# A change to a kernel

A Trainium2 kernel in Tile for eight cores. Each change is traced through the code before it is run; then its result is given, and at the end why.

## The inputs

From the reference program:

~~~python
D_MODEL = 1024
BATCH = 1
SEQ = 256
DEPTH = 2
GRID_W = 64
CTX_LEN = 256
N_EVEN = (DEPTH + 1) // 2
N_ODD = DEPTH // 2
EPS = 1e-6
A_CH = D_MODEL // 2
CONV_K = 31
B_CH = D_MODEL // 2
B_HEADS = 8
B_HD = B_CH // B_HEADS
CHUNK = 128
IN_E = 2 * A_CH + 2 * B_CH
QK_NOPE = 128
QK_ROPE = 64
V_HD = 128
MLA_HEADS = D_MODEL // V_HD
Q_RANK = 384
KV_RANK = 256
IN_O = Q_RANK + KV_RANK + QK_ROPE
ROPE_AXIS = QK_ROPE // 2
ROPE_FREQS = ROPE_AXIS // 2
ROPE_BASE = 10000.0
Q_BLOCK = 128
ATTN_SCALE = (QK_NOPE + QK_ROPE) ** -0.5
D_FF = 2816
N_EXPERTS = 8
TOP_K = 2
D_EXPERT = 3584
kernel_name = 'hybrid_conv_gmlp_mla_moe_dit'
_drawn_inputs = setup_float32
def setup_float32(seed: int = 0) -> dict:
    key = jax.random.key(0)
    ks = iter(jax.random.split(key, 64))
    def nrm(shape, s=1.0):
        return jax.random.normal(next(ks), shape, jnp.float32) * s
    def gain(shape):
        return 1.0 + nrm(shape, 0.02)
    D = D_MODEL
    return {
        'x': nrm((BATCH, SEQ, D)),
        'c': nrm((BATCH, D)),
        'ctx': nrm((BATCH, CTX_LEN, D)),
        'c_ctx': nrm((D,)),
        'w_ada': nrm((DEPTH, D, 6 * D), 0.5 * D ** -0.5),
        'b_ada': nrm((DEPTH, 6 * D), 0.02),
        'norm_g': gain((DEPTH, 2, D)),
        'e_w_in': nrm((N_EVEN, D, IN_E), D ** -0.5),
        'e_conv_w': nrm((N_EVEN, CONV_K, A_CH), CONV_K ** -0.5),
        'e_conv_b': nrm((N_EVEN, A_CH), 0.02),
        'e_ln_a_g': gain((N_EVEN, A_CH)),
        'e_ln_a_b': nrm((N_EVEN, A_CH), 0.02),
        'e_ln_v_g': gain((N_EVEN, B_CH)),
        'e_ln_v_b': nrm((N_EVEN, B_CH), 0.02),
        'e_w_s': nrm((N_EVEN, B_HEADS, CHUNK, CHUNK), CHUNK ** -0.5),
        'e_b_s': gain((N_EVEN, B_HEADS, CHUNK)),
        'e_w_out': nrm((N_EVEN, A_CH + B_CH, D), (A_CH + B_CH) ** -0.5),
        'e_ffn_w1': nrm((N_EVEN, D, D_FF), D ** -0.5),
        'e_ffn_w3': nrm((N_EVEN, D, D_FF), D ** -0.5),
        'e_ffn_w2': nrm((N_EVEN, D_FF, D), D_FF ** -0.5),
        'o_w_in': nrm((N_ODD, D, IN_O), D ** -0.5),
        'o_g_q': gain((N_ODD, Q_RANK)),
        'o_g_kv': gain((N_ODD, KV_RANK)),
        'o_w_uq': nrm((N_ODD, Q_RANK, MLA_HEADS * (QK_NOPE + QK_ROPE)), Q_RANK ** -0.5),
        'o_w_ukv': nrm((N_ODD, KV_RANK, MLA_HEADS * (QK_NOPE + V_HD)), KV_RANK ** -0.5),
        'o_w_o': nrm((N_ODD, MLA_HEADS * V_HD, D), (MLA_HEADS * V_HD) ** -0.5),
        'o_router': nrm((N_ODD, D, N_EXPERTS), D ** -0.5),
        'o_exp_w1': nrm((N_ODD, N_EXPERTS, D, D_EXPERT), D ** -0.5),
        'o_exp_w3': nrm((N_ODD, N_EXPERTS, D, D_EXPERT), D ** -0.5),
        'o_exp_w2': nrm((N_ODD, N_EXPERTS, D_EXPERT, D), D_EXPERT ** -0.5),
        'final_g': gain((D,)),
    }
def setup_float32(seed=0):
    import zlib
    import numpy as np
    out = dict(_drawn_inputs(seed))
    spreads = {}
    factors = {'ctx': 2.992,
     'norm_g': 3.029,
     'e_conv_b': 8.0,
     'e_ln_a_g': 22.596,
     'e_ln_a_b': 25.029,
     'e_ln_v_g': 8.0,
     'e_ln_v_b': 8.0,
     'e_b_s': 8.0,
     'o_g_q': 8.0,
     'o_g_kv': 8.0,
     'final_g': 19.71}
    for name, (base, spread) in spreads.items():
        noise = np.random.default_rng([zlib.crc32(name.encode()), seed]).standard_normal(out[name].shape)
        drawn = base * np.exp(spread * noise) if base else spread * noise
        out[name] = __import__('jax').numpy.asarray(drawn.astype(out[name].dtype))
    for name, factor in factors.items():
        out[name] = (out[name] * factor).astype(out[name].dtype)
    return out
def setup_inputs():
    return {k: jnp.asarray(v).astype(jnp.bfloat16) for k, v in setup_float32(0).items()}
~~~

## The kernel

This version passes the check below. Parts that the changes do not touch are left out, as marked.

~~~python
import numpy as np
import ml_dtypes
import concourse.bass as bass
from concourse import mybir
from concourse.dve_ops import TENSOR_MUL_SAT
FP = mybir.dt.float32
BF = mybir.dt.bfloat16
F16 = mybir.dt.float16
I32 = mybir.dt.int32
U32 = mybir.dt.uint32
A = mybir.AluOpType
AF = mybir.ActivationFunctionType
AX = mybir.AxisListType.X
EPS = 1e-6
ALL8 = ("core_a", "core_b", "hbm")
def input_shard_spec():
    s = {}
    s["x"] = (None, ALL8, None)
    s["ctx"] = (None, ALL8, None)
    s["c"] = (None, ALL8)
    s["c_ctx"] = (ALL8,)
    s["w_ada"] = (None, ALL8, None)
# ... lines 23 to 34 left out
    s["final_g"] = (ALL8,)
    return s
def _consts():
    p = np.arange(128)
# ... lines 39 to 53 left out
    C = np.cos(ang)
    S = np.sin(ang)
# ... lines 56 to 60 left out
    kt = np.zeros((8, 64, 128), np.float32)
    kt[:, :, 0:64] = 1.0
    kt[:, 0:32, 0:64] = Cf.reshape(8, 32, 64)
    kt[:, 0:32, 64:128] = Sg.reshape(8, 32, 64)
    return bf[:, :768].astype(ml_dtypes.bfloat16), f[:, :512].copy(), kt.reshape(512, 128)
def kernel(tc, ins, outs, dbg=None):
    with tc.sbuf_pool(name="com", bufs=1) as com, tc.sbuf_pool(name="sm", bufs=1) as sm, \
            tc.sbuf_pool(name="X", bufs=1) as X:
        _body(tc, ins, outs, com, sm, X, dbg)
def _body(tc, ins, outs, com, sm, X, dbg):
    pp_c = tc.psum_pool(name="ps", bufs=8)
    pp = pp_c.__enter__()
    nc = tc.nc
    V, S, T, G, Q = nc.vector, nc.scalar, nc.tensor, nc.gpsimd, nc.sync
    if dbg is None:
        dbg = lambda n, ap: None
    pid = nc.partition_id()
    PS = lambda shape, dt=FP: pp.tile(shape, dt, name="b", tag="b")
    eps_t = sm.tile([128, 1], FP, name="eps_t")
    V.memset(eps_t[:], EPS)
    def table(f):
        dmy = sm.tile([128, 1], FP, name="dmy", tag="dmy", bufs=1)
        S.activation(dmy[:], eps_t[:], f)
    def rsqrt_a(src, scale, n, tag, then=None, bias=True):
        q_ = sm.tile([128, n], FP, name=f"rs_y{tag}")
        y = sm.tile([128, n], FP, name=f"rs_w{tag}")
        S.activation(q_[:], src, AF.Sqrt, scale=scale, bias=eps_t[:] if bias else 0.0)
        if then is not None:
            table(then)
        V.reciprocal(y[:], q_[:])
        return y
    def warm(n):
        ps = PS([128, 512])
        for _ in range(n):
            T.matmul(ps[:], idh[:], iot[:], start=True, stop=True)
    hist = []
    gates = []
    def gate(inst):
        gates[:] = [inst]
    flight = [1300000]
    def bulk(out, in_):
        dd = Q.dma_start(out=out, in_=in_)
        if gates:
            g = gates.pop()
            tc.add_manual_dep(dd.ins, g.ins.name,
                              mybir.DependencyInfo(mybir.DependencyClass.Sync, mybir.DependencyReason.DATA), reason="bulk gate")
        n = 2
        for x in out.shape:
            n *= x
        left = flight[0] - n
        for h, hn in reversed(hist):
            left -= hn
            if left < 0:
                tc.add_manual_dep(dd.ins, h.ins.name,
                                  mybir.DependencyInfo(mybir.DependencyClass.Sync, mybir.DependencyReason.DATA), reason="bulk depth")
                break
        hist.append((dd, n))
        return dd
    XS = (0, 43008, 86016)
    XW = 129024
    rE0 = com.tile([128, 8, 32], FP, name="rE0")
    rE1 = com.tile([128, 8, 64], FP, name="rE1")
    rE1b = com.tile([128, 8, 64], FP, name="rE1b")
    rSt = com.tile([128, 8, 8], FP, name="rSt")
    HT = com.tile([128, 8, 512], F16, name="HT")
    HT2 = HT
    recA = com.tile([128, 8, 32], F16, name="recA")
    L = com.tile([128, 8, 64], F16, name="L")
    recF = com.tile([128, 4, 1024], F16, name="recF")
    recL = com.tile([128, 8, 288], F16, name="recL")
    recX = com.tile([128, 2, 128], FP, name="recX")
    RT = com.tile([128, 2, 18], FP, name="RT")
    recY = recF[:].bitcast(BF).rearrange("p b c -> p (b c)").rearrange("p (R f) -> p R f", R=8)
    H = HT[:].rearrange("p R f -> p (R f)")[:, 0:2048].rearrange("p (a c) -> p a c", a=2)
    rZ = com.tile([128, 8, 2], FP, name="rZ")
    GRP = [list(range(8))]
    xT = sm.tile([128, 512], BF, name="xT")
    cT = sm.tile([128, 2], BF, name="cT")
    wada = X.tile([128, 2, 6144], BF, name="wada", offset=XS[1])
    wa_src = ins["w_ada"].rearrange("l p n -> p l n")
    cbf_d, cf_d, kt_d = _consts()
    cb_t = nc.inline_tensor(cbf_d, name="cbf")
    cf_t = nc.inline_tensor(cf_d, name="cff")
    kt_t = nc.inline_tensor(kt_d, name="ckt")
    cb = sm.tile([128, 768], BF, name="cb")
    cf = sm.tile([128, 512], FP, name="cf")
    ktab = sm.tile([128, 128], FP, name="ktab")
    prow = X.tile([128, 128], BF, name="prow", offset=XW + 13440)
    mrow = X.tile([48, 128], BF, name="mrow", offset=XW + 13952)
    ex = {}
    def load_expert(e, s, part=None):
        base = XS[s] + (e % 2) * 22528
        if e % 2 == 0:
            o13, o2 = base, base + 14336
        else:
            o13, o2 = base + 6144, base
        if e not in ex:
            ex[e] = [X.tile([128, 8, 2, 448], BF, name=f"ex13_{e}", offset=o13), None, None]
        if part not in (1, "w2", "t"):
            w13 = ex[e][0]
            for i in {"a": (0, 1), "b": (2, 3), "a0": (0,), "a1": (1,)}.get(part, (0, 1, 2, 3)):
                hf, j = divmod(i, 2)
                for n in (("o_exp_w1", "o_exp_w3")[j],):
                    bulk(w13[:, hf * 4:hf * 4 + 4, j ^ (e % 2), :],
                         ins[n][0, e, hf * 512:hf * 512 + 512, :].rearrange("(k p) c -> p k c", p=128))
        if part == "t":
            bulk(ex[e][1][:, 2], ins["o_exp_w2"][0, e, 256:384, :])
        if part in (None, 1, "w2"):
            wt = ex[("t", e // 2)] if e % 2 else X.tile([128, 1024], BF, name=f"ext{e}", offset=XS[s] + 20480)
            ex[("t", e // 2)] = wt
            w2 = X.tile([128, 3, 1024], BF, name=f"ex2_{e}", offset=o2)
# ... lines 172 to 178 left out
    owin = X.tile([128, 8, 704], BF, name="owin", offset=XW)
    wuq = X.tile([128, 3, 192], BF, name="wuq", offset=XW + 11264)
    wukv = X.tile([128, 2, 256], BF, name="wukv", offset=XW + 12416)
    grow = sm.tile([5, 128], BF, name="grow")
    iot = sm.tile([128, 512], F16, name="iot")
    apad_ = X.tile([128, 288], F16, name="apad", offset=XW + 19456)
    apad = apad_
    engines_all = {mybir.EngineType.PE, mybir.EngineType.Activation, mybir.EngineType.DVE, mybir.EngineType.Pool, mybir.EngineType.SP}
    with tc.collective(replica_groups=GRP, sems=19,
                       shared_outs=[t[:] for t in (rE0, rE1, rE1b, rSt, HT, recA, L, recF, recL, recX, RT, rZ)]) as cc, \
            tc.manual_schedule(engines=engines_all):
        sems = list(cc.sems)
        def send(dsts, srcs, pat):
            s = sems.pop(0)
            n = 0
            for d, m in zip(dsts, srcs):
                n += cc.remote_dma_broadcast_einops(d, m, remote_sem=s, **pat)
            return lambda: cc.wait_inc(s, n, acquire=list(dsts))
        AGP = dict(repeat="R p f -> S p R f")
        A2A = dict(rearrange="R p S f -> S p R f")
        AGT = dict(repeat="R (a i) c -> S (R i) a c", sizes=dict(a=2, i=16))
        Q.dma_start(out=cT[:, 0:1], in_=ins["c"][0:1, :].rearrange("o p -> p o"))
        S.dma_start(out=cT[:, 1:2], in_=ins["c_ctx"][:].rearrange("(p o) -> p o", o=1))
        Q.dma_start(out=wada[:, 0, 0:1024], in_=wa_src[:, 0, 0:1024])
        S.dma_start(out=xT[0:32, :], in_=ins["x"][0, :, 0:512])
        G.dma_start(out=prow[0:96, :], in_=ins["b_ada"].rearrange("l (v p) -> (l v) p", p=128))
        Q.dma_start(out=wada[:, 0, 1024:2048], in_=wa_src[:, 0, 1024:2048])
        S.dma_start(out=xT[64:96, :], in_=ins["x"][0, :, 512:1024])
        G.dma_start(out=prow[96:128, :], in_=ins["norm_g"].rearrange("l n (k p) -> (l n k) p", p=128))
        G.dma_start(out=mrow[0:31, 0:64], in_=ins["e_conv_w"][0])
        G.dma_start(out=mrow[31:32, 0:64], in_=ins["e_conv_b"][:, :])
        G.dma_start(out=mrow[32:40, 0:64], in_=ins["e_ln_a_g"].rearrange("o (R c) -> (o R) c", c=64))
        G.dma_start(out=mrow[40:48, 0:64], in_=ins["e_ln_a_b"].rearrange("o (R c) -> (o R) c", c=64))
# ... lines 212 to 216 left out
        idh = sm.tile([128, 128], F16, name="idh")
        identf, J64 = cf[:, 0:128], cf[:, 128:256]
        win = X.tile([128, 8, 4, 64], BF, name="win", offset=XS[1] + 24576)
        wsr = X.tile([128, 128], BF, name="wsr", offset=XW + 13696)
        lvg = sm.tile([128, 2, 64], BF, name="lvg")
        bsb = sm.tile([128, 128], BF, name="bsb")
# ... lines 223 to 226 left out
        scT = sm.tile([128, 2], F16, name="scT")
        S.activation(scT[:], cT[:], AF.Silu)
        V.memset(apad_[:], 0.0)
        def ada_tiles(ps, c0, l, vs, w):
            for v in vs:
                for k in range(8):
                    T.matmul(ps[:, c0:c0 + w], wada[:, l, (v * 8 + k) * 128:(v * 8 + k + 1) * 128], scT[:, 0:w], start=True, stop=True)
                    c0 += w
        pa = PS([128, 32])
        ada_tiles(pa, 0, 0, (0, 1), 2)
        sE0 = sm.tile([128, 32], FP, name="sE0")
        V.tensor_copy(sE0[:], pa[:])
        w_E0 = send([rE0[:]], [sE0[:]], AGP)
        V.tensor_copy(idh[:], ident)
        pt = PS([128, 1024], BF)
        T.transpose(pt[:, 0:128], prow[:], ident)
        parT = sm.tile([128, 128], FP, name="parT")
# ... lines 244 to 249 left out
        def mod_tables(tag, sh, sc, l, vs, n):
            t0 = sm.tile([128, 8, 2], FP, name=f"mt{tag}")
            Gm = sm.tile([128, 4, 2, 2], FP, name=f"mg{tag}")
            Sh = sm.tile([128, 4, 2, 2], FP, name=f"ms{tag}")
            V.tensor_tensor(t0[:], sc, bc2(bada1[:, l, vs[1], :]), op=A.add)
            V.tensor_tensor(kg(Gm[:]), gk(t0[:]), gk(bc2(ng[:, l, n, :])), op=A.mult)
            V.tensor_tensor(kg(Sh[:]), gk(sh), gk(bc2(bada[:, l, vs[0], :])), op=A.add)
            return Gm, Sh
        b1_ = sm.tile([128, 96], FP, name="bada1")
        V.tensor_scalar_add(b1_[:], parT[:, 0:96], 1.0)
        bada1 = b1_[:].rearrange("p (l v k) -> p l v k", l=2, v=6)
        def rstd_of(xin, tag, then=None):
            junk = X.tile([128, 512], BF, name=f"junk{tag}", offset=XW + 14336)
            ss = sm.tile([128, 2], FP, name=f"ss{tag}")
            n = 1 if tag == "n0" else 2
            w = 512 // n
            for h in range(n):
                S.activation(junk[:, h * w:h * w + w], xin[:, h * w:h * w + w], AF.Square, accum_out=ss[:, h:h + 1])
            if tag == "n0":
                table(AF.Sqrt)
            p1 = PS([128, 1])
            for h in range(n):
                T.matmul(p1[:], J64, ss[:, h:h + 1], start=(h == 0), stop=(h == n - 1))
            return rsqrt_a(p1[:], -2.0, 1, tag, then)
        def resid(x, tm, ps, gt, prev):
            hs = [slice(h * 256, h * 256 + 256) for h in range(2)]
            for cs in hs:
                V.tensor_tensor(tm[:, cs], ps[:, cs], gt[:, cs], op=A.mult)
            for cs in hs:
                V.tensor_tensor(x[:, cs], tm[:, cs], prev[:, cs], op=A.add)
        def norm_pre(xin, tag):
            rs = rstd_of(xin, tag)
            xn = X.tile([128, 512], F16, name=f"xn{tag}", offset=XW + 15360)
            pt = PS([128, 1024], F16)
            pt_ = PS([128, 1024], F16)
            V.tensor_scalar_mul(xn[:, 0:256], xin[:, 0:256], rs[:])
            S.activation(xn[:, 256:512], xin[:, 256:512], AF.Copy, scale=rs[:])
            for kk in range(4):
                T.transpose((pt if kk < 3 else pt_)[:, kk * 128:kk * 128 + 128], xn[:, kk * 128:kk * 128 + 128], idh[:])
            return pt, pt_
        last_pay = []
        def norm_mod(pt, tag, Gm, Sh, halves=1, after=None):
            hm = X.tile([128, 512], FP, name=f"hm{tag}", offset=XW + 16384)
            pay = X.tile([128, 512], F16, name=f"pay{tag}", offset=XW + 18432)
            pt, pt_ = pt
            fl = lambda t: t[:].rearrange("p kk g w -> p (kk g w)")
            for t in range(12, 16):
                S.activation(pay[:, t * 32:t * 32 + 32], pt_[:, t * 32:t * 32 + 32], AF.Identity,
                             scale=fl(Gm)[:, t:t + 1], bias=fl(Sh)[:, t:t + 1])
            for h in range(halves):
                n = (8, 4)[h] if halves == 2 else 12
                b32 = lambda t, h: fl(t)[:, h * 8:h * 8 + n].unsqueeze(2).broadcast_to([128, n, 32])
                v3 = lambda ap, h: ap[:, h * 256:h * 256 + n * 32].rearrange("p (t l) -> p t l", l=32)
                V.tensor_tensor(v3(hm[:], h), v3(pt[:, 0:512], h), b32(Gm, h), op=A.mult)
                last_pay[:] = [V.tensor_tensor(v3(pay[:], h), v3(hm[:], h), b32(Sh, h), op=A.add)]
                if after:
                    after(h, pay)
            return pay
        ptx = norm_pre(xT[:], "n0")
        w_E0()
        ada0 = sm.tile([128, 2, 8, 2], FP, name="ada0")
        V.tensor_reduce(ada0[:].rearrange("p v k w -> p (v k w)"), rE0[:].rearrange("p R t -> p t R"), axis=AX, op=A.add)
        Gm0, Sh0 = mod_tables("0", ada0[:, 0], ada0[:, 1], 0, (0, 1), 0)
        w_HT = []
        norm_mod(ptx, "n0", Gm0, Sh0, 2, lambda h, pay: w_HT.append(
            send([HT[:, :, h * 256:h * 256 + 256]], [pay[:, h * 256:h * 256 + 256]], AGP)))
        dbg("HT", HT)
        G.dma_start(out=lvg[:, 0, :], in_=ins["e_ln_v_g"][0:1, :].broadcast_to([128, 64]))
        G.dma_start(out=lvg[:, 1, :], in_=ins["e_ln_v_b"][0:1, :].broadcast_to([128, 64]))
        G.dma_start(out=bsb[:], in_=ins["e_b_s"][0, 0:1, :].broadcast_to([128, 128]))
# ... lines 320 to 323 left out
        mp = sm.tile([128, 48], FP, name="mp")
        V.tensor_copy(mp[:], pt[:, 0:48])
        pe1 = PS([128, 128])
        diag = X.tile([128, 31, 128], BF, name="diag", offset=XS[1] + 28672)
        mph = sm.tile([128, 32], FP, name="mph")
        V.tensor_scalar_mul(mph[:, 0:31], mp[:, 0:31], 0.5)
        def diags(k0, k1):
            for k in range(k0, k1):
                V.tensor_scalar_mul(diag[:, k, :], ident, mph[:, k:k + 1])
# ... lines 333 to 336 left out
        wout = X.tile([128, 8, 1024], BF, name="wout", offset=XS[2])
        def load_wout(hh, q):
            bulk(wout[q * 64:q * 64 + 64, hh * 4:hh * 4 + 4, :],
                 ins["e_w_out"][0, q * 512 + hh * 256:q * 512 + hh * 256 + 256, :].rearrange("(R c) n -> c R n", c=64))
        for hh, q in ((0, 0), (0, 1), (1, 0)):
            load_wout(hh, q)
        sE1 = sm.tile([128, 128], FP, name="sE1")
# ... lines 344 to 346 left out
        def chan(q):
            ps = PS([128, 256])
            for k in range(8):
                for w in range(2):
                    T.matmul(ps[w * 64:w * 64 + 64, :].rearrange("p (R l) -> p R l", R=8), win[:, k, q, :],
                             HTv[:, k % 4, k // 4, w], start=(k == 0), stop=(k == 7))
            return ps
        psv = PS([128, 4, 64])
        for w in range(2):
# ... lines 356 to 362 left out
        gv = X.tile([128, 4, 64], FP, name="gv", offset=XW + 20544)
        gv2 = X.tile([128, 4, 64], FP, name="gv2", offset=XW + 21568)
        S.activation(gv[:], psv[:], AF.Gelu_apprx_tanh)
        psg = chan(1)
        th = X.tile([128, 256], FP, name="th", offset=XW + 16384)
        S.activation(th[:], psg[:], AF.Tanh, scale=0.5)
        st = sm.tile([128, 8], FP, name="st")
        V.tensor_tensor(gv2[:], gv[:], gv[:], op=A.mult)
        V.tensor_reduce(st[:, 0:4], gv[:], axis=AX, op=A.add)
        V.tensor_reduce(st[:, 4:8], gv2[:], axis=AX, op=A.add)
        wsT = sm.tile([128, 128], BF, name="wsT")
        V.tensor_copy(wsT[:], pt2[:, 0:128])
        diags(13, 16)
        w_St = send([rSt[:]], [st[:]], AGP)
        psa = chan(0)
        V.scalar_tensor_tensor(apad[:, 15:271], th[:], 1.0, psa[:], op0=A.add, op1=A.mult)
        diags(16, 31)
        psu = chan(2)
        gu = X.tile([128, 256], F16, name="gu", offset=XW + 22592)
        S.activation(gu[:], psu[:], AF.Gelu_apprx_tanh)
        table(AF.Sqrt)
        psc = PS([128, 256])
        for k in range(31):
            T.matmul(psc[:], diag[:, k, :], apad[:, k:k + 256], start=(k == 0), stop=(k == 30))
        w_St()
        sst = sm.tile([128, 8], FP, name="sst")
        V.tensor_reduce(sst[:], rSt[:].rearrange("p R t -> p t R"), axis=AX, op=A.add)
        V.tensor_scalar_mul(sst[:], sst[:], 1.0 / 512)
        m2 = sm.tile([128, 4], FP, name="m2v")
        V.tensor_tensor(m2[:], sst[:, 0:4], sst[:, 0:4], op=A.mult)
        V.tensor_tensor(m2[:], sst[:, 4:8], m2[:], op=A.subtract)
        rvq = sm.tile([128, 4], FP, name="rvq")
        S.activation(rvq[:], m2[:], AF.Sqrt, bias=eps_t[:])
        bc4 = lambda ap: ap.unsqueeze(2).broadcast_to([128, 4, 64])
        lb = lambda i: lvg[:, i:i + 1, :].broadcast_to([128, 4, 64])
        vh = X.tile([128, 4, 64], F16, name="vh", offset=XW + 23616)
# ... lines 399 to 401 left out
        V.tensor_tensor(gv[:], gv[:], lb(0), op=A.mult)
        V.tensor_tensor(vh[:], gv[:], lb(1), op=A.add)
        ada_tiles(pe1, 0, 0, (2, 3, 4, 5), 2)
        pss = PS([128, 2, 128])
# ... lines 406 to 408 left out
        bo = X.tile([128, 8, 32], F16, name="bo", offset=XW + 24128)
        V.tensor_tensor(gv2[:].rearrange("p a c -> p (a c)").rearrange("p (a c) -> p a c", a=2), pss[:],
                        bsb[:].unsqueeze(1).broadcast_to([128, 2, 128]), op=A.add)
        V.tensor_tensor(bo[:].rearrange("p S l -> p (S l)"), gv2[:].rearrange("p a c -> p (a c)"), gu[:], op=A.mult)
        ac = X.tile([128, 8, 32], F16, name="ac", offset=XW + 23104)
        gate(S.activation(ac[:].rearrange("p S l -> p (S l)"), psc[:], AF.Identity, bias=mp[:, 31:32]))
        load_wout(1, 1)
        wf1 = X.tile([128, 8, 352], BF, name="wf1", offset=XS[2] + 16384)
        wf3 = X.tile([128, 8, 352], BF, name="wf3", offset=XS[2] + 22016)
        wf2 = X.tile([128, 3, 1024], BF, name="wf2", offset=XS[2] + 27648)
# ... lines 419 to 424 left out
        S.copy(sE1[:, 0:64], pe1[:, 0:64])
        w_A = send([recA[:]], [ac[:]], A2A)
        w_E1a = send([rE1[:]], [sE1[:, 0:64]], AGP)
        w_bo = send([L[64:128, :, 0:32], L[64:128, :, 32:64]], [bo[0:64], bo[64:128]], A2A)
        ada1 = sm.tile([128, 128], FP, name="ada1")
        aL0 = ada1[:, 0:64].rearrange("p (v k w) -> p v k w", v=4, w=2)
        aL1 = ada1[:, 64:96].rearrange("p (v k w) -> p v k w", v=2, w=2)
        aL1x = ada1[:, 96:128].rearrange("p (v k) -> p v k", v=4)
        def row_prep(tag, cols, V=V):
            hi = sm.tile([128, 8, 2], BF, name=f"rbh{tag}")
            lo = sm.tile([128, 8, 2], BF, name=f"rbl{tag}")
            V.tensor_copy(hi[:], cols)
            V.tensor_tensor(lo[:], cols, hi[:], op=A.subtract)
            return lambda: row_exp(tag, hi, lo)
        def row_exp(tag, hi, lo):
            exps = []
            for i, h in enumerate((hi, lo)):
                ex_ = (rE1b if tag == "d" else rE1)[:].rearrange("p R t -> p (R t)").bitcast(BF)[:, i * 512:i * 512 + 512].rearrange("p (t l) -> p t l", l=32)
                nc.vector.tensor_copy(ex_, h[:].rearrange("p k w -> p (k w)").unsqueeze(2).broadcast_to([128, 16, 32]))
                exps.append(ex_)
            return exps
        def row_bcast(tag, exps):
            ps = PS([128, 512])
            for k in range(8):
                g, kk = k // 4, k % 4
                for i in range(2):
                    T.matmul(ps[g * 64:g * 64 + 64, kk * 128:kk * 128 + 128], exps[i][:, 2 * k:2 * k + 2, :], ident,
                             start=(i == 0), stop=(i == 1))
            return lambda: row_copy(tag, ps)
        def row_copy(tag, ps):
            out = sm.tile([128, 512], FP, name=f"rb{tag}", tag="rbout", bufs=3)
            S.copy(out[:], ps[:])
            return out
        def cols2(tag, src, bias, V=V):
            t = sm.tile([128, 8, 2], FP, name=f"cl{tag}")
            if len(src.shape) == 2:
                src = src.unsqueeze(2).broadcast_to([128, 8, 2])
            V.tensor_tensor(t[:], src, bias.unsqueeze(2).broadcast_to([128, 8, 2]), op=A.add)
            return t
        w_A()
        sqA = X.tile([128, 8, 32], BF, name="sqA", offset=XW + 17408)
        V.tensor_tensor(sqA[:], recA[:], recA[:], op=A.mult)
        w_E1a()
        G.tensor_tensor(rE1[:, 0:4], rE1[:, 0:4], rE1[:, 4:8], op=A.add)
        G.tensor_tensor(rE1[:, 0:2], rE1[:, 0:2], rE1[:, 2:4], op=A.add)
        G.tensor_tensor(ada1[:, 0:64], rE1[:, 0], rE1[:, 1], op=A.add)
        ea = row_prep("a", cols2("a", aL0[:, 0], bada[:, 0, 2], G)[:], G)
        psm0, psm1 = PS([128, 32]), PS([128, 32])
# ... lines 473 to 476 left out
        mu = sm.tile([128, 32], F16, name="mu")
        va = sm.tile([128, 32], FP, name="va")
        S.activation(va[:], psm0[:], AF.Square)
        V.tensor_copy(mu[:], psm0[:])
        V.tensor_tensor(va[:], psm1[:], va[:], op=A.subtract)
        sa = sm.tile([128, 32], FP, name="sa")
        ra = sm.tile([128, 32], FP, name="ra")
        S.activation(sa[:], va[:], AF.Sqrt, bias=eps_t[:])
        table(AF.Silu)
        ah = X.tile([128, 8, 32], FP, name="ah", offset=XW + 20544)
        bR = lambda t: t[:].unsqueeze(1).broadcast_to([128, 8, 32])
# ... lines 488 to 491 left out
        V.tensor_tensor(ah[:], ah[:], bR(ra), op=A.mult)
        V.tensor_tensor(ah[:], ah[:], b32_(40), op=A.add)
        for w in range(2):
            S.activation(L[0:64, :, w * 32:w * 32 + 32], ah[w * 64:w * 64 + 64], AF.Silu)
# ... lines 496 to 501 left out
        for R in range(8):
            if R == 4:
                gate02 = row_bcast("a", ea)()
                table(AF.Sqrt)
            for g in range(2):
                T.matmul(psx[g * 64:g * 64 + 64, :], L[:, R, :], wout[:, R, g * 512:g * 512 + 512], start=(R == 0), stop=(R == 7))
        x1 = sm.tile([128, 512], FP, name="x1", tag="xr", bufs=2)
        tm = X.tile([128, 512], FP, name="tm1", offset=XW + 16384)
# ... lines 510 to 513 left out
        def snd2(h, pay):
            w_H2.append(send([HT2[:, :, h * 256:h * 256 + 256]], [pay[:, h * 256:h * 256 + 256]], AGP))
        warm(3)
        ada_tiles(pe1, 64, 1, (0, 1), 2)
# ... lines 518 to 523 left out
        V.tensor_copy(sE1[:, 64:128], pe1[:, 64:128])
        w_E1b = send([rE1b[:]], [sE1[:, 64:128]], AGP)
        bulk(wuq[:], ins["o_w_uq"][0].rearrange("(k p) c -> p k c", p=128))
        bulk(wukv[:], ins["o_w_ukv"][0].rearrange("(k p) c -> p k c", p=128))
# ... lines 528 to 530 left out
        load_expert(1, 0, "a0")
        for dst, src in ((grow[0:3, :], ins["o_g_q"].rearrange("o (k p) -> (o k) p", p=128)),
                         (grow[3:5, :], ins["o_g_kv"].rearrange("o (k p) -> (o k) p", p=128)),
                         (ktab[64:128, :], kt_t[bass.ds(pid * 64, 64), :])):
            G.dma_start(out=dst, in_=src)
        fgb = sm.tile([128, 128], BF, name="fgb")
        rout = sm.tile([128, 8, 8], BF, name="rout")
        G.dma_start(out=fgb[:], in_=ins["final_g"].rearrange("(o c) -> o c", o=1).broadcast_to([128, 128]))
        routf = sm.tile([128, 8, 8], FP, name="routf")
        G.dma_start(out=rout[:], in_=ins["o_router"][0].rearrange("(k p) e -> p k e", p=128))
# ... lines 541 to 543 left out
        for half in range(2):
            for m in range(3):
                M = 128 if m < 2 else 96
# ... lines 547 to 554 left out
        w_E1b()
        V.tensor_reduce(ada1[:, 64:128], rE1b[:].rearrange("p R t -> p t R"), axis=AX, op=A.add)
        eb = row_prep("b", cols2("b", aL0[:, 3], bada[:, 0, 5])[:])()
        for m in range(3):
            M = 128 if m < 2 else 96
            p1, p3 = pss_[m]
            sl = X.tile([128, 512], F16, name=f"sl{m}", offset=XW + 20544 + (m % 2) * 1024)
            S.activation(sl[0:M], p1[0:M], AF.Silu)
            gt = X.tile([128, 4, 8, 16], F16, name=f"gt{m}", offset=XS[2] + 33792 + m * 1024)
# ... lines 564 to 566 left out
        yf = X.tile([128, 4, 1024], F16, name="yf", offset=XS[2])
        s = sems.pop(0)
        n = 0
        for b in range(4):
            for hh in range(2):
                ps = PS([128, 512])
                for m in range(3):
                    M = 128 if m < 2 else 96
                    T.matmul(ps[:], gts[m][0:M, b], wf2[0:M, m, hh * 512:hh * 512 + 512], start=(m == 0), stop=(m == 2))
                mm = (V.tensor_copy if hh else S.copy)(yf[:, b, hh * 512:hh * 512 + 512], ps[:])
            n += cc.remote_dma_broadcast_einops(recF[:, b, :], yf[:, b, :], remote_sem=s, rearrange="R (S i) c -> S (R i) c")
        table(AF.Sqrt)
        gate(mm)
        wo = X.tile([128, 1024], BF, name="wo", offset=XS[2] + 22528)
        yo = X.tile([128, 2, 1024], F16, name="yo", offset=XS[2] + 24576)
# ... lines 582 to 591 left out
        gl = sm.tile([128, 5], FP, name="gl")
        V.tensor_copy(gl[:], pt[:, 0:5])
        wuqh = X.tile([128, 3, 192], F16, name="wuqh", offset=XS[2] + 38912)
        wukvh = X.tile([128, 2, 256], F16, name="wukvh", offset=XS[2] + 40064)
        wrot = X.tile([128, 3, 64], F16, name="wrot", offset=XS[2] + 41088)
# ... lines 597 to 604 left out
        cc.wait_inc(s, n, acquire=[recF[:]])
# ... lines 606 to 609 left out
        x2 = sm.tile([128, 512], FP, name="x2", tag="xr", bufs=2)
        tm = X.tile([128, 512], FP, name="tm2", offset=XW + 16384)
        resid(x2, tm, psx, gate05, x1)
        dbg("x2", x2)
        warm(5)
        pt = norm_pre(x2[:], "n2")
        warm(4)
        pay = norm_mod(pt, "n2", Gm2, Sh2)
        qn = X.tile([128, 384], F16, name="qn", offset=XW + 15360)
        V.memset(qn[64:128, 320:384], 0.0)
        ec = row_prep("c", cols2("c", aL1x[:, 0], bada[:, 1, 2])[:])()
        psq, psq2 = PS([128, 512]), PS([128, 512])
        for kk in range(4):
            for g in range(2):
                k = g * 4 + kk
                c0 = (kk * 2 + g) * 64
                T.matmul(psq[0:64, 0:384], pay[:, c0:c0 + 64], owin[:, k, 0:384], start=(kk + g == 0), stop=(kk + g == 4))
                T.matmul(psq2[64:128, 0:320], pay[:, c0:c0 + 64], owin[:, k, 384:704], start=(kk + g == 0), stop=(kk + g == 4))
        bc_c = row_bcast("c", ec)
        junk = X.tile([128, 512], BF, name="junkq", offset=XW + 14336)
        ssq = sm.tile([128, 1], FP, name="ssq")
        S.activation(junk[0:64, 0:384], psq[0:64, 0:384], AF.Square, scale=384 ** -0.5, accum_out=ssq[0:64])
        r1 = X.tile([128, 64], FP, name="r1", offset=XW + 16384)
        r2 = X.tile([128, 64], FP, name="r2", offset=XW + 16640)
        kp = psq2[64:128, 256:320]
        V.tensor_tensor(r1[64:128], kp, ktab[64:128, 0:64], op=A.mult)
        h4 = lambda ap: ap.rearrange("p (x h f) -> p x h f", x=2, h=2)
        for h in range(2):
            V.tensor_tensor(h4(r2[64:128])[:, :, h, :], h4(kp)[:, :, 1 - h, :], h4(ktab[64:128, 64:128])[:, :, h, :], op=A.mult)
        S.activation(junk[64:128, 0:256], psq2[64:128, 0:256], AF.Square, scale=256 ** -0.5, accum_out=ssq[64:128])
        V.tensor_tensor(qn[64:128, 256:320], r1[64:128], r2[64:128], op=A.add)
        rq = rsqrt_a(ssq[:], 1.0, 1, "q")
        V.tensor_scalar_mul(qn[0:64, 0:384], psq[0:64, 0:384], rq[0:64])
        S.activation(qn[64:128, 0:256], psq2[64:128, 0:256], AF.Copy, scale=rq[64:128])
        table(AF.Exp)
        pt = PS([128, 1024], F16)
        pl = X.tile([128, 288], F16, name="pl", offset=XW + 16896)
        for k in (0, 1, 2):
            T.transpose(pt[:, k * 128:k * 128 + 128], qn[:, k * 128:k * 128 + 128], idh[:])
        ptv = pt[:, 0:384].rearrange("p (k l) -> p k l", k=3)
        V.tensor_copy(pl[:, 0:96].rearrange("p (k l) -> p k l", k=3), ptv[:, :, 0:32])
        mm = V.tensor_copy(pl[:, 96:288].rearrange("p (k l) -> p k l", k=3), ptv[:, :, 64:128])
        gate(mm)
        load_expert(2, 1, "b")
        load_expert(2, 1, 1)
        load_expert(3, 1, "a0")
        w_L = send([recL[:]], [pl[:]], AGP)
        warm(7)
        gate12 = bc_c()
        ed = row_prep("d", cols2("d", aL1x[:, 1], bada[:, 1, 3])[:])()
        t14 = cols2("e", aL1x[:, 2], bada1[:, 1, 4])
        V.tensor_tensor(t14[:], t14[:], ng[:, 1, 1, :].unsqueeze(2).broadcast_to([128, 8, 2]), op=A.mult)
        ee = row_prep("e", t14[:])()
        gate15 = sm.tile([128, 8], FP, name="gate15")
        V.tensor_tensor(gate15[:], aL1x[:, 3], bada[:, 1, 5], op=A.add)
        w_L()
        dbg("recL", recL)
        rl = recL[:]
        psn = PS([128, 256])
        psr = PS([128, 256])
        r8 = lambda ap: ap.rearrange("p (R l) -> p R l", R=8)
        for k in range(3):
# ... lines 672 to 680 left out
        qT = X.tile([128, 256], F16, name="qT", offset=XW + 17536)
        S.copy(qT[:], psn[:])
        qr1 = X.tile([128, 256], FP, name="qr1", offset=XW + 18048)
        qr2 = X.tile([128, 256], FP, name="qr2", offset=XW + 19072)
        qr = X.tile([128, 256], F16, name="qr", offset=XW + 20096)
        V.tensor_tensor(qr1[0:64], psr[0:64], cf[0:64, 256:512], op=A.mult)
        V.tensor_tensor(qr2[0:64], psr[64:128], cf[64:128, 256:512], op=A.mult)
        V.tensor_tensor(qr[0:64], qr1[0:64], qr2[0:64], op=A.add)
        kT = X.tile([128, 512], F16, name="kT", offset=XW + 20608)
        V.tensor_copy(kT[:, 0:256], psk[0][:])
# ... lines 691 to 696 left out
        vv = X.tile([128, 4, 128], F16, name="vv", offset=XW + 21632)
        S.copy(vv[:], psv[:])
        scale = 192.0 ** -0.5
        PT = X.tile([128, 2, 4, 128], F16, name="PT", offset=XW + 18048)
        scs = []
# ... lines 702 to 707 left out
        for qb in range(2):
            ps = scs[qb]
            mx = sm.tile([128, 1], FP, name=f"mx{qb}")
            V.reduce_max(mx[:], ps[:], axis=AX)
            V.tensor_scalar_mul(mx[:], mx[:], -scale)
            Pm = X.tile([128, 512], F16, name=f"Pm{qb}", offset=XW + 14336 + qb * 1024)
            sm_ = sm.tile([128, 1], FP, name=f"sx{qb}")
            S.activation(Pm[:], ps[:], AF.Exp, bias=mx[:], scale=scale, accum_out=sm_[:])
            Pms.append(Pm)
            rcs.append(sm_)
        pso = PS([128, 256])
        warm(3)
        for qb in range(2):
            Pm = Pms[qb]
            rc = sm.tile([128, 1], FP, name=f"rc{qb}")
            V.reciprocal(rc[:], rcs[qb][:])
            dg = sm.tile([128, 128], F16, name=f"dg{qb}")
# ... lines 725 to 733 left out
        oT = X.tile([128, 2, 8, 16], F16, name="oT", offset=XW + 17536)
# ... lines 735 to 744 left out
        G14 = row_bcast("e", ee)()
        table(AF.Sqrt)
        warm(1)
        gate(mm)
# ... lines 749 to 752 left out
        gz = [sm.tile([128, 4, 256], BF, name=f"gz{j}") for j in range(2)]
        for j in range(2):
            V.memset(gz[j][:, 3, :], 0.0)
        one8 = sm.tile([128, 8], FP, name="one8")
        V.memset(one8[:], 1.0)
        rt = sm.tile([32, 18], FP, name="rt")
        V.memset(rt[:], 0.0)
        cc.wait_inc(so_, no_, acquire=[recF[:, 0:2]])
# ... lines 761 to 763 left out
        x3 = sm.tile([128, 512], FP, name="x3", tag="xr", bufs=2)
        tm = X.tile([128, 512], FP, name="tm3", offset=XW + 16384)
        resid(x3, tm, psx, gate12, x2)
        dbg("x3", x3)
        h2 = sm.tile([128, 512], FP, name="h2", tag="rbout", bufs=3)
        h2b = X.tile([128, 512], F16, name="h2b", offset=XW + 15360)
        G.tensor_tensor(tm[:], x3[:], G14[:], op=A.mult)
        x3r = X.tile([32, 1024], FP, name="x3r", offset=XW + 4096)
        G.tensor_copy(x3r[:, 0:512], x3[0:32, :])
        G.tensor_copy(x3r[:, 512:1024], x3[64:96, :])
        w_X = send([recX[:]], [x3r[:]], dict(rearrange="R (a i) (S c) -> S (R i) a c", sizes=dict(a=2, i=16, S=8)))
        warm(4)
        rs = rstd_of(x3[:], "n3", AF.Exp)
        warm(4)
        for hf in range(2):
            cs = slice(hf * 256, hf * 256 + 256)
            V.scalar_tensor_tensor(h2[:, cs], tm[:, cs], rs[:], sh13[:, cs], op0=A.mult, op1=A.add)
            S.copy(h2b[:, cs], h2[:, cs])
        w_H = send([H[:, :, 0:512], H[:, :, 512:1024]], [h2b[0:32], h2b[64:96]], AGT)
        ptf = [PS([128, 256]), PS([128, 256])]
        for kk in range(4):
            T.transpose(ptf[kk // 2][:, kk % 2 * 128:kk % 2 * 128 + 128], h2[:, kk * 128:kk * 128 + 128], identf)
        h2T = sm.tile([128, 512], FP, name="h2T", tag="rbout", bufs=3)
# ... lines 787 to 795 left out
        gdt = [pm.tile([128, 4, 256], FP, name=f"gd{j}") for j in range(2)]
# ... lines 797 to 799 left out
        t8 = sm.tile([32, 8], FP, name="t8")
        i8 = sm.tile([32, 8], U32, name="i8")
        f8 = sm.tile([32, 8], FP, name="f8")
        V.max(t8[:], lg[:])
        dm = sm.tile([32, 1], FP, name="dm")
        V.tensor_tensor(dm[:], t8[:, 1:2], t8[:, 0:1], op=A.subtract)
        S.activation(rt[:, 16:17], dm[:], AF.Exp)
        table(AF.Silu)
        V.max_index(i8[:], t8[:], lg[:])
        V.tensor_copy(f8[:], i8[:])
        for j in range(2):
            V.tensor_scalar(rt[:, j * 8:j * 8 + 8], iot[0:32, 0:8], f8[:, j:j + 1], None, op0=A.is_equal)
        w_RT = send([RT[:]], [rt[:]], AGT)
        w_H()
        w_RT()
        Mb = sm.tile([128, 2, 8], BF, name="Mb")
        gate(V.tensor_tensor(Mb[:], RT[:, :, 0:8], RT[:, :, 8:16], op=A.add))
        flight[0] = 2600000
        load_expert(3, 1, "t")
        load_expert(4, 2)
        load_expert(5, 2)
        psp = pm.tile([128, 2, 256], FP, name="upC", tag="upC", bufs=1)[:].rearrange("p b c -> p (b c)")[:, 0:24].rearrange("p (a e) -> p a e", a=3)
# ... lines 822 to 826 left out
        wps = pm.tile([128, 2, 256], FP, name="upB", tag="upB", bufs=1)
        for _ in range(3):
            T.matmul(wps[:].rearrange("p b c -> p (b c)"), idh[:], iot[:], start=True, stop=True)
        ci = sm.tile([128, 16], I32, name="ci")
        V.tensor_scalar_max(ci[:, 0:8], psp[:, 2, :], 1.0)
        posm = sm.tile([128, 2, 8], FP, name="posm")
        V.scalar_tensor_tensor(posm[:], psp[:, 0:2, :], 1.0, Mb[:], op0=A.add, op1=A.mult)
        cnts = sm.tile([128, 3, 8], FP, name="cnts")
        S.copy(cnts[:], psp)
        s12 = sm.tile([128, 2, 2], FP, name="s12")
        so = sm.tile([128, 2, 8], FP, name="so")
        g7 = sm.tile([128, 2], FP, name="g7")
        def offsets():
            cnt = cnts[:, 2, :]
            no = sm.tile([128, 8], FP, name="no")
            V.tensor_tensor_scan(no[:], one8[:], cnt, 0.0, op0=A.mult, op1=A.add)
            V.tensor_tensor(no[:], no[:], cnt, op=A.subtract)
            V.tensor_copy(ci[:, 8:16], no[:])
            V.tensor_tensor(so[:], cnts[:, 0:2, :], no[:].unsqueeze(1).broadcast_to([128, 2, 8]), op=A.add)
        def slots():
            V.tensor_scalar_add(so[:, :, 7], so[:, :, 7], 4096.0)
            for j in range(2):
                so2 = sm.tile([128, 2, 8], FP, name=f"so2{j}")
                V.tensor_tensor(so2[:], so[:], RT[:, :, j * 8:j * 8 + 8], op=A.mult)
                V.tensor_reduce(s12[:, j, :], so2[:], axis=AX, op=A.add)
            gg2 = sm.tile([128, 2], FP, name="gg2")
            V.tensor_scalar_add(gg2[:], RT[:, :, 16], 1.0)
            V.reciprocal(gg2[:], gg2[:])
            V.tensor_tensor(RT[:, :, 17], RT[:, :, 16], gg2[:], op=A.mult)
            V.tensor_copy(RT[:, :, 16], gg2[:])
            V.tensor_tensor(g7[:], RT[:, :, 7], RT[:, :, 16], op=A.mult)
            V.tensor_tensor(gg2[:], RT[:, :, 15], RT[:, :, 17], op=A.mult)
            V.tensor_tensor(g7[:], g7[:], gg2[:], op=A.add)
        yT = X.tile([128, 8, 768], BF, name="yT", offset=XW + 8192)
        G.memset(yT[:, :, 0:512], 0.0)
# ... lines 862 to 864 left out
        gsel = sm.tile([128, 1], FP, name="gsel")
        ghi = sm.tile([128, 1], BF, name="ghi")
        glo = sm.tile([128, 1], BF, name="glo")
        gxs = rE1b[:].rearrange("p R t -> p (R t)").bitcast(BF)[:, 768:1024].rearrange("p (i c) -> p i c", i=2)
        def combine_tables():
            for a in range(2):
                G.tensor_scalar(Sg[:, a, :], iot[:], s12[:, 0, a:a + 1], RT[:, a, 16:17], op0=A.is_equal, op1=A.mult)
                G.tensor_scalar(sgt, iot[:], s12[:, 1, a:a + 1], RT[:, a, 17:18], op0=A.is_equal, op1=A.mult)
                G.tensor_tensor(Sg[:, a, :], Sg[:, a, :], sgt, op=A.add)
                G.tensor_scalar(S7[:, a, :], iot[:, 1:257], posm[:, a, 7:8], g7[:, a:a + 1], op0=A.is_equal, op1=A.mult)
            G.tensor_copy(gsel[:], gate15[:, bass.ds(pid, 1)])
            G.tensor_copy(ghi[:], gsel[:])
            G.tensor_tensor(glo[:], gsel[:], ghi[:], op=A.subtract)
            for i, gg in enumerate((ghi, glo)):
                G.tensor_copy(gxs[:, i, :], gg[:].broadcast_to([128, 128]))
# ... lines 880 to 882 left out
        def mk_S(e):
            Se[e] = X.tile([128, 2, 256], BF, name=f"Se{e}", offset=XW + 20480 + (e % 2) * 1024)
            for a in range(2):
                V.tensor_scalar(Se[e][:, a, :], iot[:, 1:257], posm[:, a, e:e + 1], None, op0=A.is_equal)
# ... lines 887 to 891 left out
        def rload(nm, E, q):
            E.reg_load(regs[nm][4 * q:4 * q + 4], ci[0:1, 4 * q:4 * q + 4])
            dst, lo_, hi_ = (nss, 1, 256) if q < 2 else (offs, 0, 512)
            dst.setdefault(nm, []).extend([E.snap(regs[nm][4 * q + i], min_val=lo_, max_val=hi_) for i in range(4)])
        def shapes(nm, E, which, qs=(0, 1)):
            for i, w in which:
                for q in qs:
                    E.move_shape([E.shape_register(8 * i + 4 * q + j) for j in range(4)],
                                 [[(1, nss[nm][4 * q + j]), w, (1, 1), (1, 1)] for j in range(4)])
# ... lines 901 to 905 left out
        def d(ap, E, e, w=0):
            return ap.shape_from_register(E.shape_register(8 * w + e))
        def gather(e, j):
            if j == 0:
                xs[e] = X.tile([128, 8, 256], BF, name=f"xs{e}", offset=XW + (e % 2) * 4096)
            ps = gdt[j]
            for c in range(4):
                k = 4 * j + c
                for a in range(2):
                    T.matmul(d(ps[:, c, :], T, e), H[:, a, k * 128:k * 128 + 128], d(Se[e][:, a, :], T, e),
                             start=(a == 0), stop=(a == 1))
            o = xs[e][:, 4 * j:4 * j + 4, :]
            if j == 1:
                V.tensor_copy(d(o, V, e), d(ps[:], V, e))
            else:
                S.activation(d(o, S, e), d(ps[:], S, e), AF.Copy)
        def mulv(o, a, b):
            V.custom_op(TENSOR_MUL_SAT, out=o, in0=a, in1=b, s0=3.0e38, s1=-3.0e38)
        def up(e):
            w13 = ex[e][0][:].rearrange("p k w c -> p k (w c)")
            psA = pm.tile([128, 4, 256], FP, name="upA", tag="upA", bufs=1)
            psB = pm.tile([128, 2, 256], FP, name="upB", tag="upB", bufs=1)
            psC = pm.tile([128, 2, 256], FP, name="upC", tag="upC", bufs=1)
# ... lines 929 to 931 left out
            sl = X.tile([128, 4, 260], BF, name=f"esl{e}", offset=XW + 22528)
# ... lines 933 to 935 left out
                def one(h, m, ph, p_, sh_, q_):
                    ps, i_ = at(p_)
                    mulv(d(gt[h, m, :], V, e, 3), d(ps[ph, i_, :], V, e, 3), d(sl[sh_, q_, 0:256], V, e, 3))
                def two(h, m, ph, p_, sh_, q_):
                    ps, i_ = at(p_)
                    mulv(d(gt[h, m:m + 2], V, e, 1), d(ps[ph, i_:i_ + 2, :], V, e, 1), d(sl[sh_, q_:q_ + 2, 0:256], V, e, 2))
# ... lines 942 to 971 left out
        def down(e):
            _, w2, wt = ex[e]
            if e == 7:
                y7 = X.tile([128, 8, 256], BF, name="y7", offset=XW)
                ex["y7"] = y7
                G.memset(y7[:], 0.0)
            for j in range(2):
                ps = gdt[j]
                for c in range(4):
                    c0 = (4 * j + c) * 128
                    for m in range(4):
                        lh = w2[:, m, c0:c0 + 128] if m < 3 else wt[:, c0:c0 + 128]
                        T.matmul(d(ps[:, c, :], T, e), lh, d(gz[e % 2][:, m, :], T, e), start=(m == 0), stop=(m == 3))
                if j == 0:
                    if e < 7:
                        V.tensor_copy(yT[:, 0:4, bass.ds(offs["V"][e], 256)], ps[:])
                    else:
                        V.tensor_copy(d(y7[:, 0:4, :], V, e), d(ps[:], V, e))
                elif e < 7:
                    S.copy(yT[:, 4:8, bass.ds(offs["S"][e], 256)], ps[:])
                else:
                    V.tensor_copy(d(y7[:, 4:6, :], V, e, 1), d(ps[:, 0:2], V, e, 1))
                    S.activation(d(y7[:, 6:8, :], S, e, 2), d(ps[:, 2:4], S, e, 2), AF.Copy)
# ... lines 995 to 997 left out
        def combine_transposes():
            ct = pm.tile([128, 4, 256], FP, name="upA", tag="upA", bufs=1)[:].rearrange("p c f -> p (c f)")
# ... lines 1000 to 1003 left out
                    T.transpose(gbf[:, (b * 2 + a) * 128:(b * 2 + a) * 128 + 128], Sg[:, a, b * 128:b * 128 + 128], ident)
            for b in range(2):
                for a in range(2):
                    T.transpose(gbf[:, 1024 + (b * 2 + a) * 128:1024 + (b * 2 + a) * 128 + 128], S7[:, a, b * 128:b * 128 + 128], ident)
            for i in range(2):
                T.matmul(psg, gxs[:, i, :], ident, start=(i == 0), stop=(i == 1))
            S.copy(SgT.rearrange("p b a t -> p (b a t)"), gbf[:, 0:1024])
            S.copy(S7T.rearrange("p b a t -> p (b a t)"), gbf[:, 1024:1536])
            S.copy(gbc, psg)
        offsets()
        gather(0, 0)
        gather(0, 1)
        rload("T", T, 1)
        shapes("T", T, ((0, (1, 1)),), (1,))
        rload("S", S, 1)
        shapes("S", S, ((0, (256, 4)),), (1,))
        shapes("S", S, ((1, (260, 4)), (2, (256, 2))))
        rload("V", V, 1)
        shapes("V", V, ((0, (256, 4)),), (1,))
        shapes("V", V, ((1, (256, 2)), (2, (260, 2)), (3, (1, 1))))
        mk_S(1)
        for q in (2, 3):
            rload("S", S, q)
            rload("V", V, q)
        for e in range(8):
            up(e)
            if e < 7:
                gather(e + 1, 1)
                if e < 6:
                    mk_S(e + 2)
            if e == 7:
                table(AF.Sqrt)
            down(e)
            if e == 1:
                slots()
            if e == 2:
                combine_tables()
            if e == 6:
                s8a = sems.pop(0)
                n8a = cc.remote_dma_broadcast_einops(recY, yT[:, :, 0:512], remote_sem=s8a, **A2A)
        rec7 = recL[:].bitcast(BF)[:, :, 0:256]
        w_8b = send([rec7], [ex["y7"][:]], A2A)
        cc.wait_inc(s8a, n8a, acquire=[recF[:]])
        bank = lambda n: pm.tile([128, 2, 256], FP, name=n, tag=n, bufs=1)[:].rearrange("p b c -> p (b c)")
        upB, upC = [pm.tile([128, 2, 256], FP, name=t, tag=t, bufs=1)[:] for t in ("upB", "upC")]
        psy = [t[:, 0, :].rearrange("p (b c) -> p b c", b=2) for t in (upB, upC)]
        psy7 = [t[:, 1, 0:128] for t in (upB, upC)]
        upA = pm.tile([128, 4, 256], FP, name="upA", tag="upA", bufs=1)
        psc = [upA[:, 2 * a, 0:128] for a in range(2)]
        ysb = X.tile([128, 6, 128], BF, name="ysb", offset=XW + 6144)
        for b in range(4):
            for R in range(8):
                T.matmul(psy[b // 2][:, b % 2, :], recY[:, R, b * 128:b * 128 + 128], ident, start=(R == 0), stop=(R == 7))
            if b % 2:
                V.tensor_tensor(ysb[:, b - 1:b + 1], psy[b // 2], gbc.unsqueeze(1).broadcast_to([128, 2, 128]), op=A.mult)
        w_X()
        for a in range(2):
            T.matmul(psc[a], identf, recX[:, a, :], start=True, stop=False)
        for a in range(2):
            for b in range(4):
                T.matmul(psc[a], SgT[:, b, a, :], ysb[:, b, :], start=False, stop=False)
        w_8b()
        for b in range(2):
            for R in range(8):
                T.matmul(psy7[b], rec7[:, R, b * 128:b * 128 + 128], ident, start=(R == 0), stop=(R == 7))
            V.tensor_tensor(ysb[:, 4 + b], psy7[b], gbc, op=A.mult)
        for a in range(2):
            for b in range(2):
                T.matmul(psc[a], S7T[:, b, a, :], ysb[:, 4 + b, :], start=False, stop=(b == 1))
        xg = X.tile([128, 2, 128], BF, name="xg", offset=XW + 5632)
        fs = sm.tile([128, 2], FP, name="fs")
        fj = X.tile([128, 128], BF, name="fj", offset=XW + 7680)
        for a in range(2):
            S.activation(fj[:], psc[a], AF.Square, accum_out=fs[:, a:a + 1])
            V.tensor_tensor(xg[:, 1 - a], psc[1 - a], fgb[:], op=A.mult)
        recZ = HT[:].bitcast(BF).rearrange("p R f -> p (R f)")[:, 0:2048].rearrange("p (R f) -> p R f", R=8)
        w_Z = send([recZ, rZ[:]], [xg[:].rearrange("p a c -> p (a c)"), fs[:]], AGP)
        w_Z()
        fsum = sm.tile([128, 2], FP, name="fsum")
        V.tensor_reduce(fsum[:], rZ[:].rearrange("p R a -> p a R"), axis=AX, op=A.add)
        rf = rsqrt_a(fsum[:], 1.0 / 1024, 2, "f")
        oz = X.tile([128, 2, 8, 128], BF, name="oz", offset=XW + 8192)
        for a in range(2):
            n = 5 if a else 8
            V.tensor_scalar_mul(oz[:, a, 0:n], recZ[:, 0:n, a * 128:a * 128 + 128], rf[:, a:a + 1])
            if a:
                S.activation(oz[:, a, n:8], recZ[:, n:8, a * 128:a * 128 + 128], AF.Copy, scale=rf[:, a:a + 1])
            o = outs[0][0].rearrange("(R a i) c -> a R i c", a=2, i=16)[a]
            (S if a else Q).dma_start(out=o, in_=oz[:, a].rearrange("p R c -> p (R c)"))
    pm_c.__exit__(None, None, None)
~~~

## The check

Each version is built for the chip and then run in the instruction-level simulator with its race detector on. The run must end, and the outputs must be finite and agree with the reference within bounds. A version can fail by a data race, a semaphore race, a deadlock, NaN or inf, wrong values, a read of memory that it has not written, or a refusal by the build. The simulator fills memory that was never written with NaN and refuses most reads of bytes that still belong to an earlier tile. Tile gives a tile its slot at its first write; tiles of one tag take their slots in the order in which the code first writes them, while other ready work may be reordered; a deadlock over slots is found when the kernel is built. The race detector takes semaphore waits and drains, with what follows from them, as order. Queue order serves between TensorE's matmuls and transposes, except in the row-tile case below; on another engine it does not order a compute instruction's write after an earlier compute instruction's read, whatever the distance. It also counts as data races, when nothing orders them, two engines on one PSUM bank and 32-partition quadrant, reads included; two matmuls from different row tiles of one tiling mode into one bank and quadrant; and two Pool instructions in which different Q7 cores both read or both write the same 16 partitions, the cores being counted from each operand's start partition. A wait on an engine's compute instruction covers its earlier compute instructions. Most reads of SBUF or PSUM bytes last written under another tensor's name are refused, padding included.

## Change 1, to the kernel above

~~~diff
--- before.py
+++ after.py
@@ -88,6 +88,10 @@
         if then is not None:
             table(then)
         V.reciprocal(y[:], q_[:])
+        return y
+    def rsqrt_g(src, n, tag):
+        y = sm.tile([128, n], FP, name=f"rs_w{tag}")
+        G.tensor_scalar(y[:], src, EPS, -0.5, op0=A.add, op1=A.pow)
         return y
     def warm(n):
         ps = PS([128, 512])
@@ -638,7 +642,7 @@
             V.tensor_tensor(h4(r2[64:128])[:, :, h, :], h4(kp)[:, :, 1 - h, :], h4(ktab[64:128, 64:128])[:, :, h, :], op=A.mult)
         S.activation(junk[64:128, 0:256], psq2[64:128, 0:256], AF.Square, scale=256 ** -0.5, accum_out=ssq[64:128])
         V.tensor_tensor(qn[64:128, 256:320], r1[64:128], r2[64:128], op=A.add)
-        rq = rsqrt_a(ssq[:], 1.0, 1, "q")
+        rq = rsqrt_g(ssq[:], 1, "q")
         V.tensor_scalar_mul(qn[0:64, 0:384], psq[0:64, 0:384], rq[0:64])
         S.activation(qn[64:128, 0:256], psq2[64:128, 0:256], AF.Copy, scale=rq[64:128])
         table(AF.Exp)
@@ -1031,8 +1035,6 @@
                 gather(e + 1, 1)
                 if e < 6:
                     mk_S(e + 2)
-            if e == 7:
-                table(AF.Sqrt)
             down(e)
             if e == 1:
                 slots()
@@ -1074,14 +1076,14 @@
         fs = sm.tile([128, 2], FP, name="fs")
         fj = X.tile([128, 128], BF, name="fj", offset=XW + 7680)
         for a in range(2):
-            S.activation(fj[:], psc[a], AF.Square, accum_out=fs[:, a:a + 1])
+            S.activation(fj[:], psc[a], AF.Square, scale=1.0 / 32, accum_out=fs[:, a:a + 1])
             V.tensor_tensor(xg[:, 1 - a], psc[1 - a], fgb[:], op=A.mult)
         recZ = HT[:].bitcast(BF).rearrange("p R f -> p (R f)")[:, 0:2048].rearrange("p (R f) -> p R f", R=8)
         w_Z = send([recZ, rZ[:]], [xg[:].rearrange("p a c -> p (a c)"), fs[:]], AGP)
         w_Z()
         fsum = sm.tile([128, 2], FP, name="fsum")
         V.tensor_reduce(fsum[:], rZ[:].rearrange("p R a -> p a R"), axis=AX, op=A.add)
-        rf = rsqrt_a(fsum[:], 1.0 / 1024, 2, "f")
+        rf = rsqrt_g(fsum[:], 2, "f")
         oz = X.tile([128, 2, 8, 128], BF, name="oz", offset=XW + 8192)
         for a in range(2):
             n = 5 if a else 8
~~~

### Trace

1. Hunks, in order.
 - `rsqrt_a` keeps its own `return y`. A new `rsqrt_g(src, n, tag)` makes one sm tile `rs_w{tag}` of shape [128, n] fp32 and writes it with one Pool `tensor_scalar`, add EPS then pow -0.5. The old `return y` line closes it.
 - `rq` comes from `rsqrt_g(ssq[:], 1, "q")`: reads ssq [128,1], writes rs_wq.
 - `table(AF.Sqrt)` at e == 7 goes; it touched only dmy and eps_t.
 - The final Square takes `scale=1.0 / 32`, into fj and fs.
 - `rf` comes from `rsqrt_g(fsum[:], 2, "f")`: reads fsum [128,2], writes rs_wf.
 No semaphore from `sems`, PSUM tag or offset changes.

2. Function bodies. Does the split leave `rsqrt_a` without a return? The added lines put `return y` directly after `V.reciprocal(y[:], q_[:])`, and the former one follows the Pool instruction. `G` and `sm` are bound in `_body` before either def. The names rs_wq and rs_wf were already made by the old calls with the same shapes; rs_yq and rs_yf vanish, so space shrinks.

3. Operand legality. The Trainium skill's PSUM page says GpSimd cannot touch PSUM. Is either source in PSUM? `ssq = sm.tile([128, 1], FP, name="ssq")` and `fsum = sm.tile([128, 2], FP, name="fsum")` are SBUF, as are the outputs. Both span partitions 0 to 127 on input and output, so core k handles 16k to 16k+15 on each side. EPS and -0.5 are immediates. The kernel already runs a two-op `G.tensor_scalar` in `combine_tables`. Whether Pool accepts `pow` the Trainium skill does not say; no printed line or rule refuses it, so a small uncertainty stays open.

4. Who writes ssq? `accum_out=ssq[0:64]` from psq and `accum_out=ssq[64:128]` from psq2 fill all 128 rows under that name. The psq matmuls run 8 times (kk 0..3, g 0..1), with start at kk+g==0 and stop at kk+g==4, into rows 0:64, columns 0:384; psq2 gets rows 64:128, columns 0:320. The reads 0:384 and 0:256 lie inside. Pool therefore reads no unwritten byte.

5. Values of rq. Before: Sqrt(1.0*ssq + eps), then reciprocal. Now: (ssq + 1e-6)^-0.5. The Square scales 384^-0.5 and 256^-0.5 already make ssq the mean, so both are equal. The base is at least 1e-6, so pow meets no negative or zero base and gives a finite number.

6. Order around rq. ACT writes ssq, Pool reads it, then DVE uses `rq[0:64]` and ACT uses `rq[64:128]`. Did the old ACT Sqrt also separate PSUM accesses? DVE's `psq[0:64, 0:384]` read must follow ACT's Square of that bank. Pool's wait on ACT for ssq covers both Squares, and DVE waits on Pool for rq, so the chain ACT, Pool, DVE holds, apart from Tile's own bank tracking. DVE's kp reads of psq2 against ACT's Square keep the same lines as before. DVE reads psq while ACT reads psq2: two PS tiles, different banks. qn at XW+15360 starts where junk (1024 bytes from XW+14336) ends.

7. Could Pool block? Its earlier work here includes row_prep "a" and loads. Nothing Pool waits on needs rq: ssq depends only on psq and psq2. No cycle.

8. Table removal. Does something depend on the dummy Sqrt? dmy has no reader. After e == 7 the printed ACT work is Copy and Square; no Sqrt follows, since rf left ACT. The skill's ScalarE page says the back end puts a load before every activation that needs one, so a prefetch dropped changes time only.

9. Final Square. Summed (x/32)^2 = sum(x^2)/1024. Each core sums its 128 columns, AGP gathers eight, `V.tensor_reduce(fsum[:], ...)` adds them: the mean over 1024 columns. The old path applied 1.0/1024 inside Sqrt with EPS as bias; the new adds EPS to the mean. Equal. Is a second 1/1024 left anywhere? The call passes no scale, so none. fs stays fp32; fj is junk and rounds only itself. xg uses psc unscaled, as needed.

10. Order around rf. For a = 0, ACT reads psc[0] (`upA[:, 0]`) and DVE psc[1] (`upA[:, 2]`), 2048 bytes apart, so separate banks; the scale alters no access. Pool waits on DVE's fsum; DVE's oz and ACT's `scale=rf[:, 1:2]` wait on Pool. The [128,1] fp32 slices are legal pointer scalars.

11. Weighing: no fault found. The riskiest new access is Pool's read of ssq and pow into rs_wq, closed for data by the two `accum_out` lines; acceptance of pow on Pool is the remaining doubt. Forecast: the version should pass.

Verdict before the run: it passes the check (chance of passing: 88 in 100).

### Result

The version was refused by the build.

~~~text
AssertionError: tensor_scalar on nc.gpsimd: op0=add and op1=pow must each be one of bypass, add, subtract, mult, max, min, is_equal, is_gt, is_ge, is_le, is_lt, the Pool engine's TENSOR_SCALAR op set (neuron-cc: NCC_IXCG966 "Instruction engine check failed (Pool)"; a bit-vector op pair is a Vector-engine-only form there, NCC_IBIR766). not_equal and the bit-vector ops run on nc.vector.tensor_scalar; divide, pow, mod and abs_max on neither engine's tensor_scalar
~~~

## Trying a fix

The build refuses `op0=add and op1=pow` on `nc.gpsimd`. The only such line is the new `G.tensor_scalar(y[:], src, EPS, -0.5, op0=A.add, op1=A.pow)`. The add is in the Pool set that the message lists and the pow is not. That line serves both `rq` (n = 1) and `rf` (n = 2), so the other hunks are not at fault. Step 3 left this point open but did not decide it. Moving the line to Vector would not help, since the message excludes pow from either engine's `tensor_scalar`. A repair that keeps the change's aim has to supply (src + EPS)^-0.5 without pow in a `tensor_scalar` and without ACT's Sqrt. The helper is the one place that mends both calls: a seed from the fp32 bit pattern, then Newton steps using only mult and add on Pool.

~~~diff
--- before.py
+++ after.py
@@ -92,5 +92,14 @@
     def rsqrt_g(src, n, tag):
         y = sm.tile([128, n], FP, name=f"rs_w{tag}")
-        G.tensor_scalar(y[:], src, EPS, -0.5, op0=A.add, op1=A.pow)
+        w = sm.tile([128, 2 * n], FP, name=f"rs_y{tag}")
+        u, t = w[:, 0:n], w[:, n:2 * n]
+        V.tensor_scalar_add(u, src, EPS)
+        V.tensor_copy(t, w[:].bitcast(I32)[:, 0:n])
+        V.tensor_scalar(y[:].bitcast(I32), t, -0.5, 1597463007.0, op0=A.mult, op1=A.add)
+        for _ in range(2):
+            G.tensor_tensor(t, y[:], y[:], op=A.mult)
+            G.tensor_tensor(t, t, u, op=A.mult)
+            G.tensor_scalar(t, t, -0.5, 1.5, op0=A.mult, op1=A.add)
+            G.tensor_tensor(y[:], y[:], t, op=A.mult)
         return y
     def warm(n):
~~~

Only add and mult remain. The seed reads the bits of src + EPS as an integer and is off by at most about 3.5 percent; two Newton steps leave about 5e-6, far below bf16 rounding. Rounding the bits to fp32 moves the seed negligibly. Tile orders Vector and Pool. The scratch tile takes the old `rs_y` names, with 8 or 16 bytes per partition. The remaining risk is the integer view of an fp32 tile, though integer-to-float and float-to-integer writes both occur elsewhere on Vector. Chance of passing: 86 in 100.

The patched version passed the check.

The patch cures the fault: the build accepts the seed and the Newton steps, and the outputs stay within bounds in the simulator; the patched version was not run on a chip. The change's aim is kept, since neither `rq` nor `rf` uses ACT's Sqrt, but one Pool instruction becomes three Vector and eight Pool instructions. Both calls share the helper, so the printed code shows no other place to mend. The seed's and result's error sizes were not measured.

## Why change 1 failed

What decides the case is a rule of the build, stated in its own message: an ALU op has to belong to the op set of the engine and of the instruction form that carries it. Before the change both results came from `rsqrt_a`, an `AF.Sqrt` activation followed by `V.reciprocal`, and the printed Pool `tensor_scalar` calls used comparison and multiply, so no printed line broke the rule.

On a chip. The build refuses this version, so no program exists and nothing reaches a chip.

The trace in hindsight. Step 3 went wrong in the weight that it gave its open point. It settled operands, memory and partitions, then wrote "no printed line or rule refuses it, so a small uncertainty stays open", and leaned on "The kernel already runs a two-op `G.tensor_scalar` in `combine_tables`". Those calls use `op0=A.is_equal, op1=A.mult`; they show that two ops are allowed, not that `pow` may be one of them. Step 11 named the open point as the remaining doubt, yet the forecast stayed at 88 in 100.

The printed code held a hint: no `A.pow` appears in the printed lines before the change, and the roots shown there are `AF.Sqrt` activations. That made `pow` the least supported thing in the diff, though the list itself stands only in the message.

Step 10 is right that `upA[:, 0]` and `upA[:, 2]` lie 2 × 256 × 4 = 2048 bytes apart. The value arithmetic of steps 5 and 9 holds. The patched version keeps the 1/32 scale of the final Square and both calls of the helper, and its values passed; the `pow` line itself was never built, so its values were not tested. No second fault showed.

To carry over. When a change gives an engine an ALU op that the kernel has not used there, check that op against that engine's set for that very instruction; a neighbouring call with other ops, or another instruction form, does not vouch for it.
